# A change to a kernel

A Trainium2 kernel in raw Bass. Each change is traced through the code before it is run; then its result is given, and at the end why.

## The inputs

From the reference program:

~~~python
D_MODEL = 1024
BATCH = 1
SEQ = 256
DEPTH = 1
N_HEADS = 8
HEAD_DIM = 128
ATTN_WIDTH = N_HEADS * HEAD_DIM
ROPE_THETA = 10000.0
IDX_HEADS = 8
IDX_DIM = 64
IDX_TOPK_MAX = 256
Q_BLOCK = 32
SGU_GROUPS = 8
SGU_WIDTH = 1024
SGU_GROUP_DIM = SGU_WIDTH // SGU_GROUPS
CHUNK = 128
N_GROUPS = 4
EXPERTS_PER_GROUP = 8
N_EXPERTS = N_GROUPS * EXPERTS_PER_GROUP
TOP_K_INNER = 2
D_EXPERT = 256
NORM_EPS = 1e-6
SPLIT_SIZES = (ATTN_WIDTH, ATTN_WIDTH, ATTN_WIDTH,
               IDX_HEADS * IDX_DIM, IDX_DIM, IDX_HEADS,
               SGU_WIDTH, SGU_WIDTH,
               D_MODEL, D_MODEL)
D_IN_PROJ = sum(SPLIT_SIZES)
HEAD_DIM_2 = 64
A_HEADS = 4
B_HEADS = 4
C_HEADS = 8
C_KV_HEADS = 2
A_W = A_HEADS * HEAD_DIM_2
B_W = B_HEADS * HEAD_DIM_2
C_QW = C_HEADS * HEAD_DIM_2
C_KVW = C_KV_HEADS * HEAD_DIM_2
N_BRANCH = 3
IN_SIZES = (A_W, A_W, A_W, B_W, B_W, B_W, B_HEADS, C_QW, C_KVW, C_KVW, D_MODEL, D_MODEL, D_MODEL)
IN_COLS = sum(IN_SIZES)
MOBA_BLOCK = 256
def setup_inputs(seed=0):
    out = dict(first_inputs(seed))
    for name, value in second_inputs(seed + 1).items():
        if name != "x":
            out[name + "_2"] = value
    return out
def setup_inputs(seed=0):
    import zlib
    import numpy as np
    out = dict(_drawn_inputs(seed))
    spreads = {}
    factors = {'sgu_norm_g': 2.796,
     'b_router_group': 4.862,
     'b_router_expert': 3.831,
     'ln1_2': 2.712,
     'sinks_2': 5.041,
     'conv_b_2': 3.824,
     'ln2_2': 3.273}
    for name, (base, spread) in spreads.items():
        noise = np.random.default_rng([zlib.crc32(name.encode()), seed]).standard_normal(out[name].shape)
        drawn = base * np.exp(spread * noise) if base else spread * noise
        out[name] = __import__('jax').numpy.asarray(drawn.astype(out[name].dtype))
    for name, factor in factors.items():
        out[name] = (out[name] * factor).astype(out[name].dtype)
    return out
~~~

## The kernel

This version passes the check below. Parts that the changes do not touch are left out, as marked.

~~~python
import numpy as np
import concourse.bass as bass
from concourse import mybir
from contextlib import ExitStack
P = 128
S = 256
NT = S // P
D = 1024
KT = D // P
HEADS = 8
IDX_HEADS = 8
IDX_DIM = 64
SELECT = 64
# ... lines 14 to 17 left out
BANK = 512
# ... lines 19 to 24 stand in the diff
HD2 = 64
FFN_TILES = 22
FFN_UNITS = FFN_TILES // 2
WINDOW = 128
NEG = -1e30
# ... lines 30 to 32 left out
SKEW = P + S
# ... lines 34 to 49 left out
    rows = np.zeros((34, SKEW), np.float32)
# ... lines 51 to 61 left out
def schedule():
    units, steps = [], []
    def unit(name, i, fills, dmas=1):
        units.append({"name": name, "i": i, "dmas": dmas})
        n = len(units) - 1
        out = []
        for k, f in enumerate(fills):
            out.append({"op": "pj", "kind": name, "i": f, "unit": n, "first": k == 0})
        return out
    def at(kind, i=0):
        steps.append({"op": "at", "kind": kind, "i": i})
    at("vec", 0)
# ... lines 74 to 91 stand in the diff
        steps.extend(unit("su", u, [2 * u, 2 * u + 1]))
    steps.append({"op": "sgunorm"})
    at("sguw", 0)
    at("sguw", 1)
    gates = []
# ... lines 97 to 112 left out
    for u in range(2):
        steps.extend(unit("wa", u, [2 * u, 2 * u + 1]))
        steps.extend(unit("wb", u, [2 * u, 2 * u + 1]))
# ... lines 116 to 125 stand in the diff
    units_one = len(units)
    steps.extend(unit("kvc", 0, [0, 1], 2))
    at("cum")
    for h in range(HEADS_B):
# ... lines 130 to 138 stand in the diff
    heads = HEADS_A + HEADS_B + HEADS_C
# ... lines 140 to 149 left out
    steps.extend(unit("pab", 0, range(8), 2))
    steps.extend(unit("pc", 0, range(4), 2))
# ... lines 152 to 161 stand in the diff
        n = s.get("unit")
# ... lines 163 to 173 stand in the diff
    counts, where = {"pj": 0, "at": 0}, {}
# ... lines 175 to 187 left out
def two_blocks(nc, a, out):
# ... lines 189 to 192 left out
    units, units_one, steps, counts, where = schedule()
    ctx = ExitStack()
    with ctx:
        def sb(name, shape, dt=fp32):
            return ctx.enter_context(nc.sbuf_tensor(name, shape, dt))
        def sem(name):
            return ctx.enter_context(nc.semaphore(name))
# ... lines 200 to 211 left out
        x_hi = at_kib("x_hi", 104, [P, KT, S], r32)
        x_lo = at_kib("x_lo", 112, [P, KT, S], r32)
# ... lines 214 to 225 left out
        gate_sv = sv[:, :].rearrange("p (f t) -> p f t", t=S)
        down_hi = at_kib("down_hi", 152, [P, 2 * D], r32)
        gate_ga = at_kib("gate_ga", 160, [P, KT, S])
        sgu_bias = gate_ga[:, 4:8, :].rearrange("p f t -> p (f t)")
        down_lo = at_kib("down_lo", 160, [P, 2 * D], r32)
        w_router = at_kib("w_router", 152, [P, KT, P])
        router_hi = at_kib("router_hi", 156, [P, KT, P], r32)
        router_lo = at_kib("router_lo", 160, [P, KT, P], r32)
        router_rows = at_kib("router_rows", 164, [P, S])
        mreg = at_kib("mreg", 168, [P, NT * D])
        xs_tok = mreg[:, :].rearrange("p (t d) -> p t d", t=NT)
        merged = mreg[:, :].rearrange("p (f t) -> p f t", t=S)
# ... lines 238 to 251 left out
        merged2 = breg[:, 0:KT * S].rearrange("p (f t) -> p f t", t=S)
# ... lines 253 to 256 left out
        key_mask = breg[:, 9 * S:9 * S + 384]
        lp = at_kib("lp", 196, [P, 2, 384])
        ptb = at_kib("ptb", 199, [P, 2, 384])
        score, work = ptb[:, 0, :], ptb[:, 1, :]
        wi_rows = lp[0:IDX_HEADS, 0, 0:S]
        forget = [v_tok[:, 0, 640:D], v_tok[:, 1, 640:D], qk[:, 13 * S:13 * S + 384], qk[:, 13 * S + 384:16 * S]]
        ident = at_kib("ident", 202, [P, P])
        later = at_kib("later", 202.5, [P, P])
        tri = at_kib("tri", 203, [P, S])
# ... lines 266 to 279 left out
        m8 = cell(16)
# ... lines 281 to 283 left out
        rows_a, rows_b = qk[:, 0:P], qk[0:88, P:2 * P]
# ... lines 285 to 290 left out
        e_cell = [v_tok[:, 1, 64 * n:64 * n + 64].rearrange("p (t e) -> p t e", t=NT) for n in range(10)]
# ... lines 292 to 301 left out
        ps = ctx.enter_context(nc.psum_tensor("ps", [P, 8, BANK], fp32))
# ... lines 303 to 307 left out
        router_zero, rows_ready = sem("router_zero"), sem("rows_ready")
        x_in, vec_in, tab_in, misc_in, pos_in = sem("x_in"), sem("vec_in"), sem("tab_in"), sem("misc_in"), sem("pos_in")
        bias_out, bias_in, normf_in, lnf_in, out_done = sem("bias_out"), sem("bias_in"), sem("normf_in"), sem("lnf_in"), sem("out_done")
        pj_full, at_full = sem("pj_full"), sem("at_full")
        pj_free = [sem(f"pj_free{n}") for n in range(4)]
        at_free = [sem(f"at_free{n}") for n in range(4)]
        dve_done, act_done, pool_done = sem("dve_done"), sem("act_done"), sem("pool_done")
# ... lines 315 to 321 left out
        score_added, score_ready = sem("score_added"), sem("score_ready")
        causal_ready, picked, mask_ready = sem("causal_ready"), sem("picked"), sem("mask_ready")
        sgu_var, sgu_pow, sgu_normed = sem("sgu_var"), sem("sgu_pow"), sem("sgu_normed")
# ... lines 325 to 331 stand in the diff
        pick_ready, gate_pick_ready = sem("pick_ready"), sem("gate_pick_ready")
# ... lines 333 to 348 left out
            def step(self, ins):
                self.n += 1
                ins.then_inc(self.done, 1)
                self.eng.wait_ge(self.done, self.n)
# ... lines 353 to 358 left out
        def wait_read(eng, op, kind, i):
            n = where[kind, i]
            for b in range(4):
                if n >= b:
                    eng.wait_ge((pj_free if op == "pj" else at_free)[b], (n - b) // 4 + 1)
# ... lines 364 to 371 left out
        def parts(n, cols=UNIT):
            return [w[:, n % STAGES, 0:KT * UNIT // cols * cols].rearrange("p (k c) -> p k c", c=cols) for w in (w_hi, w_lo)]
# ... lines 374 to 377 left out
        def head2(h):
            if h < HEADS_A:
                return "a", h // 2, 2 + h // 2, h % 2, h * HD2, h
            if h < HEADS_A + HEADS_B:
                b = h - HEADS_A
                return "b", 4 + b // 2, 6 + b // 2, b % 2, 256 + b * HD2, b
            c = h - HEADS_A - HEADS_B
            return "c", 8 + c % 4, 12, c // 4, 512 + (c // 4) * HD2, HEADS_A + c
# ... lines 386 to 391 left out
        def _(eng):
# ... lines 393 to 399 left out
            def load(n):
# ... lines 401 to 429 left out
                elif name == "pab":
                    dst = staged(n).rearrange("p (k c) -> p k c", c=D)
                    eng.dma_start(dst[:, 0:2, :], a["w_pa_2"][0].rearrange("(k p) n -> p k n", p=P)).then_inc(full, 16)
                    eng.dma_start(dst[:, 2:4, :], a["w_pb_2"][0].rearrange("(k p) n -> p k n", p=P)).then_inc(full, 16)
                elif name == "pc":
                    dst = staged(n).rearrange("p (k c) -> p k c", c=D)
                    src = a["w_pc_2"][0].rearrange("(j k p) n -> j p k n", j=2, p=HD2)
                    for j in range(2):
                        eng.dma_start(dst[j * HD2:(j + 1) * HD2, :, :], src[j]).then_inc(full, 16)
# ... lines 439 to 444 stand in the diff
                load(n)
# ... lines 446 to 516 left out
        def _(eng):
# ... lines 518 to 523 left out
            def by_features(bank, c0, w, c, x=(x_hi, x_lo), f0=0, k0=0, kt=KT):
                for k in range(kt):
                    last = three(ps[:, bank, c0:c0 + S], [p[:, k0 + k, c:c + P] for p in w], [p[:, f0 + k, :] for p in x],
                                 k == 0, k == kt - 1)
                return last
# ... lines 529 to 533 left out
            def fill_pj(s):
                n, kind, i = s["n"], s["kind"], s["i"]
                bank = n % 4
# ... lines 537 to 548 stand in the diff
                    for m in range(2):
                        last = by_features(bank, m * S, w, ((i % 2) * 2 + m) * P)
# ... lines 551 to 587 left out
            def fill_at(s):
                n, kind, i = s["n"], s["kind"], s["i"]
                bank = 4 + n % 4
                at_wait_free(eng, n)
                if kind == "vec":
                    if i == 0:
                        eng.wait_ge(vec_in, 16 * 9)
                    src, r = ((rows_a, P), (rows_b, 88))[i]
                    last = eng.transpose(ps[:, bank, 0:r], src, ident[0:r, 0:r])
                elif kind == "wit":
# ... lines 598 to 607 stand in the diff
                elif kind == "score":
# ... lines 609 to 619 left out
                elif kind == "mix":
                    if i == 0:
                        eng.wait_ge(sgu_normed, 2)
                        wait_read(eng, "at", "sguw", 1)
                    for m in range(2):
                        g = 2 * i + m
                        for t in range(NT):
                            last = mm(ps[:, bank, m * S + t * P:m * S + (t + 1) * P], sv_tok[:, t, g * P:(g + 1) * P],
                                      sgu_wt[:, g, :], start=True, stop=True)
# ... lines 629 to 636 stand in the diff
                        _, qt, kt, half, _, _ = head2(i - HEADS)
                        rows = slice(half * HD2, half * HD2 + HD2)
# ... lines 639 to 645 left out
                elif kind == "av":
                    wait_read(eng, "at", "pt", i)
                    if i == 0:
                        wait_read(eng, "pj", "v", 3)
                    if i < HEADS:
                        o, v0, v1 = ps[:, bank, 0:S], v_tok[:, 0, i * P:(i + 1) * P], v_tok[:, 1, i * P:(i + 1) * P]
                    else:
                        _, _, _, half, c, _ = head2(i - HEADS)
                        o = ps[half * HD2:half * HD2 + HD2, bank, 0:S]
# ... lines 655 to 668 stand in the diff
                    for t in range(NT):
# ... lines 670 to 677 left out
            def norm(i):
                eng.wait_ge(xs_ready, NT * (i + 1))
                if i > 0:
                    for b in range(4):
                        fills = sum(1 for s in steps[:steps.index(cur)] if s["op"] == "pj" and s["n"] % 4 == b)
                        eng.wait_ge(pj_free[b], fills)
                for b in range(4):
                    for m in range(2):
                        for t in range(NT):
                            k = 2 * b + m
                            last = eng.transpose(ps[:, b, m * S + t * P:m * S + (t + 1) * P],
                                                 xs_tok[:, t, k * P:(k + 1) * P], ident[:, :])
# ... lines 690 to 705 stand in the diff
                passes = eng.value_load(npass_i[0:1, 0:1], min_val=1, max_val=S // CAP)
                with eng.Fori(0, passes) as r:
                    with eng.Fori(0, QUADS) as q:
# ... lines 709 to 750 left out
                        for half in range(2):
                            eng.wait_ge((y_a, y_b)[half], it + 2)
                            for t in range(NT):
                                last = mm(ps[:, 4 + 2 * t + half, :], spread[:, t * P:(t + 1) * P],
                                          y_slots[:, half * BANK:(half + 1) * BANK], start=False, stop=False,
# ... lines 756 to 766 stand in the diff
# ... lines 767 to 793 left out
            for cur in steps:
                if cur["op"] == "pj":
                    fill_pj(cur)
                elif cur["op"] == "at":
# ... lines 798 to 803 stand in the diff
                    ffn()
        @block.scalar
        def _(eng):
            act = eng.activation
# ... lines 808 to 820 stand in the diff
            eng.dma_start(sgu_raw, a["sgu_w"][0].rearrange("g t s -> t g s")).then_inc(misc_in, 16)
            eng.dma_start(sgu_bias, a["sgu_b"][0].rearrange("g t -> (g t)").unsqueeze(0).broadcast_to([P, D])).then_inc(misc_in, 16)
            eng.dma_start(b_router[:, 0:GROUPS], a["b_router_group"].broadcast_to([P, GROUPS])).then_inc(misc_in, 16)
            eng.dma_start(b_router[:, GROUPS:], a["b_router_expert"].broadcast_to([P, EXPERTS])).then_inc(misc_in, 16)
            eng.dma_start(b_f, a["b_f_2"].broadcast_to([P, HEADS_B])).then_inc(misc_in, 16)
# ... lines 826 to 830 left out
            def norm(i):
# ... lines 832 to 837 stand in the diff
                    for m in range(2):
                        k = 2 * b + m
                        act(x_hi[:, k, :], ps[:, b, m * S:(m + 1) * S], ACT.Copy, scale=vec[:, g0 + k:g0 + k + 1]).then_inc(xf_act, 1)
            def split(n, half):
                u = units[n]
                if half == 0:
                    eng.wait_ge(loaded[u["stage"]], u["loaded"])
                    if n >= STAGES:
                        eng.wait_ge(pj_full, units[n - STAGES]["read"])
                cols = slice(half * u["size"] // 2, (half + 1) * u["size"] // 2)
                act(w_hi[:, n % STAGES, cols], staged(n)[:, cols], ACT.Copy).then_inc(hi_ready, 1)
            def split_tiles(hi, src, f):
                act(hi[:, f:f + 2, :], src[:, f:f + 2, :], ACT.Copy).then_inc(act_split, 1)
# ... lines 851 to 931 left out
            def trig():
                eng.wait_ge(ang_ready, 1)
                act(sin_t, ang, ACT.Sin).then_inc(trig_ready, 1)
                eng.wait_ge(ang_ready, 2)
                act(cos_t, turns, ACT.Sin).then_inc(trig_ready, 1)
            def router():
                eng.wait_ge(router_exp, 1)
                act(g_cell[1], g_cell[0], ACT.Exp).then_inc(router_exp, 1)
                eng.wait_ge(router_exp, 3)
                act(one_cell[4], one_cell[3], ACT.Exp).then_inc(router_exp, 1)
# ... lines 942 to 979 left out
                def unit(u, p, more=True):
                    eng.wait_ge(ff_up, u + 1)
                    for m in range(4):
                        at = (m // 2) * FFN_TILES + m % 2
                        last = act(conv[:, p, m, :], ps[:, 2 * p + m // 2, (m % 2) * S:(m % 2 + 1) * S], ACT.Identity,
                                   bias=col(vec, C_CONVB + at, u), scale=col(vec, C_TAP2 + at, u))
                    last.then_inc(ff_tap, 1)
                    eng.wait_ge(ff_conv, u + 2)
                    act(silu_ff[:, p, :], conv[:, p, 0:2, :].rearrange("p m t -> p (m t)"), ACT.Silu).then_inc(ff_silu, 1)
                    eng.wait_ge(ff_act, u + 1)
                    act(act_hi[:, p, :, :].rearrange("p m t -> p (m t)"), silu_ff[:, p, :], ACT.Copy).then_inc(ff_act_hi, 1)
                    eng.wait_ge(ff_down_in[p], (u - p) * 8 + 16)
                    eng.wait_ge(ff_down, u + 1)
                    act(down_hi[:, :], ff_down_stage(p), ACT.Copy).then_inc(ffd_hi, 1)
                    if more:
                        ff_split_up(u + 2, p)
# ... lines 996 to 1005 left out
            for s in steps:
# ... lines 1007 to 1010 left out
                elif s["op"] == "ffsplit":
# ... lines 1012 to 1019 stand in the diff
                        router()
# ... lines 1021 to 1033 left out
        def _(eng):
            tt, ts, stt = eng.tensor_tensor, eng.tensor_scalar, eng.scalar_tensor_tensor
# ... lines 1036 to 1042 left out
            def norm(i):
                eng.wait_ge(pow_ready, i + 1 + (i >= 2))
                newton(rstd, ms, nwt)
                for t in range(NT):
                    ts(xs_tok[:, t, :], h_tok[:, t, :], rstd[:, t:t + 1], None, ALU.mult).then_inc(xs_ready, 1)
# ... lines 1048 to 1053 stand in the diff
                    stt(x_lo[:, k, :], ps[:, k // 2, (k % 2) * S:(k % 2 + 1) * S], vec[:, g0 + k:g0 + k + 1],
                        x_hi[:, k, :].bitcast(fp32),
                        ALU.mult, ALU.subtract).then_inc(xf_dve, 1)
            def split(n, half):
                u = units[n]
                eng.wait_ge(hi_ready, 2 * n + half + 1)
                cols = slice(half * u["size"] // 2, (half + 1) * u["size"] // 2)
                tt(w_lo[:, n % STAGES, cols], staged(n)[:, cols], w_hi[:, n % STAGES, cols].bitcast(fp32), ALU.subtract).then_inc(lo_ready, 1)
            splits = [0]
            def split_tiles(lo, src, hi, f):
                splits[0] += 1
                eng.wait_ge(act_split, splits[0] + (splits[0] > 8))
                tt(lo[:, f:f + 2, :], src[:, f:f + 2, :], hi[:, f:f + 2, :].bitcast(fp32), ALU.subtract).then_inc(dve_split, 1)
# ... lines 1067 to 1081 left out
            def angles():
                eng.wait_ge(pos_in, 32)
                pos_f = k_feat[:, 5, :]
                step(eng.tensor_copy(pos_f, pos_i))
                for k in range(2):
                    step(ts(ang[:, k, :], pos_f, freq[:, k:k + 1], None, ALU.mult))
                magic = 12582912.0
                step(ts(turns, ang, float(1 / (2 * np.pi)), magic, ALU.mult, ALU.add))
                step(ts(turns, turns, magic, None, ALU.subtract))
                two_pi = 2 * np.pi
                c1 = 6.28125
                c2 = float(np.float32(np.round((two_pi - c1) * 2 ** 17) / 2 ** 17))
                c3 = float(np.float32(two_pi - c1 - c2))
                flat = lambda x: x.rearrange("p k t -> p (k t)")
                for c in (c1, c2, c3):
                    step(stt(flat(ang), flat(turns), -c, flat(ang), ALU.mult, ALU.add))
                step(ts(ang, ang, -3.1415925, 3.1415925, ALU.max, ALU.min))
                eng.sem_inc(ang_ready, 1)
                step(stt(flat(turns), flat(ang), -1.0, flat(ang), ALU.mult, ALU.max))
                step(ts(turns, turns, -1.0, float(np.pi / 2), ALU.mult, ALU.add))
                eng.sem_inc(ang_ready, 1)
# ... lines 1103 to 1122 left out
            def evac_pj(s):
# ... lines 1124 to 1135 left out
                elif kind == "wa" or (kind == "pab" and i % 2 == 0):
                    eng.wait_ge(pj_full, n + 1)
                    j = i if kind == "wa" else i // 2
                    g, out = (gate_ga, merged) if kind == "wa" else (su, merged2)
                    if i == 0:
                        wait_read(eng, "pj", *(("gb", 3) if kind == "wa" else ("g2", 11)))
                    stt(out[:, 2 * j:2 * j + 2, :], g[:, 2 * j:2 * j + 2, :], 1.0, two, ALU.add, ALU.mult).then_inc(free, 1)
                elif kind in ("wb", "pab", "pc"):
# ... lines 1144 to 1156 stand in the diff
                    part = h_tok[:, t, hf * BANK:(hf + 1) * BANK]
                    step(stt(part, src, 0.5, part, ALU.mult, ALU.add))
                    eng.sem_inc(free, 1)
                    eng.sem_inc(h_ready, 1)
                elif kind == "router":
                    eng.wait_ge(pj_full, n + 1)
# ... lines 1163 to 1168 stand in the diff
                    step(tt(x.rearrange("p (t h) -> p t h", t=NT), src[:, 0:264].rearrange("p (t c) -> p t c", t=NT)[:, :, P:P + 4],
                            b_f.unsqueeze(1).broadcast_to([P, NT, HEADS_B]), ALU.add))
                    step(eng.tensor_copy(v_tok[:, :, 512:640], src[:, 0:264].rearrange("p (t c) -> p t c", t=NT)[:, :, 0:P]))
                    eng.sem_inc(free, 1)
                    step(stt(logf, x, -1.0, x, ALU.mult, ALU.max))
                    eng.sem_inc(exp_f, 1)
# ... lines 1175 to 1180 left out
            def router(src, free):
# ... lines 1182 to 1214 left out
                eng.sem_inc(sel_ready, 1)
# ... lines 1216 to 1220 left out
                step(tt(e_cell[5], first, wide(g1, EXPERTS), ALU.mult))
# ... lines 1222 to 1236 stand in the diff
            def evac_at(s):
                n, kind, i = s["n"], s["kind"], s["i"]
                src = ps[:, 4 + n % 4, :]
                free = at_free[n % 4]
                if kind == "relbias":
                    eng.wait_ge(at_full, n + 1)
                    step(eng.tensor_copy(rel_row, src[0:12, 0:SKEW]))
                    eng.sem_inc(free, 1)
                    eng.sem_inc(relrow_ready, 1)
                elif kind == "wit":
# ... lines 1247 to 1255 stand in the diff
                        lo, hi, o = ya_lo[:, i, :], ya_hi[:, i, :], src[:, 0:S]
                    else:
                        rows, f = out2(i - HEADS)
                        lo, hi, o = o2_lo[rows, f, :], o2_hi[rows, f, :], ps[rows, 4 + n % 4, 0:S]
                    tt(lo, o, hi.bitcast(fp32), ALU.subtract).then_inc(free, 1)
                elif kind == "score":
                    eng.wait_ge(at_free[n % 4], n // 4 + 1)
# ... lines 1263 to 1285 left out
                elif kind == "qk":
# ... lines 1287 to 1314 left out
                    eng.sem_inc(lmax_ready, 1)
                    eng.wait_ge(exp_done, i + 1)
                    if sink:
                        eng.wait_ge(esink_ready, 2 * (hc + 1))
# ... lines 1319 to 1326 stand in the diff
                    eng.sem_inc(free, 1)
                elif kind == "cumrow":
                    eng.wait_ge(at_full, n + 1)
                    stt(forget[i][:, 0:P], src[:, 0:P], cum[:, i:i + 1], later[:, :], ALU.subtract, ALU.add)
                    ts(forget[i][:, P:S], src[:, 0:P], cum[:, 4 + i:5 + i], None, ALU.subtract)
# ... lines 1332 to 1352 stand in the diff
                    eng.wait_ge(pj_free[n % 4], n // 4 + 1)
# ... lines 1354 to 1402 left out
                def unit(u, p, more=True):
                    eng.wait_ge(ff_tap, u + 1)
                    for d, tap in ((1, C_TAP1), (2, C_TAP0)):
                        for m in range(4):
                            w = col(vec, tap + (m // 2) * FFN_TILES + m % 2, u)
                            part = conv[:, p, m, d:S]
                            src = ps[:, 2 * p + m // 2, (m % 2) * S:(m % 2 + 1) * S - d]
                            last = stt(part, src, w, part, ALU.mult, ALU.add)
                        last.then_inc((ff_half, ff_conv)[d - 1], 1)
                        if d == 1:
                            eng.wait_ge(ff_half, u + 1)
                    eng.wait_ge(ff_silu, u + 1)
                    tt(silu_ff[:, p, :], silu_ff[:, p, :], conv[:, p, 2:4, :].rearrange("p m t -> p (m t)"),
                       ALU.mult).then_inc(ff_act, 1)
                    eng.wait_ge(ff_act_hi, u + 1)
                    flat = lambda x: x[:, p, :, :].rearrange("p m t -> p (m t)")
                    tt(flat(act_lo), silu_ff[:, p, :], flat(act_hi).bitcast(fp32), ALU.subtract).then_inc(ff_act_lo, 1)
                    eng.wait_ge(ffd_hi, u + 1)
                    tt(down_lo[:, :], ff_down_stage(p), down_hi[:, :].bitcast(fp32), ALU.subtract).then_inc(ffd_lo, 1)
                    if more:
                        ff_split_up(u + 2, p)
# ... lines 1424 to 1439 left out
            def last_norm():
# ... lines 1441 to 1443 left out
                for t in range(NT):
                    stt(xs_tok[:, t, :], h_tok[:, t, :], rstd[:, t:t + 1], wide_g, ALU.mult, ALU.mult).then_inc(y_ready, 1)
            for s in steps:
# ... lines 1447 to 1450 left out
                elif s["op"] == "ffsplit":
# ... lines 1452 to 1465 stand in the diff
                    moe()
# ... lines 1467 to 1473 left out
        def _(eng):
# ... lines 1475 to 1494 left out
            for s in steps:
# ... lines 1496 to 1500 left out
                elif kind in ("kiwi", "qi", "q", "k"):
# ... lines 1502 to 1507 left out
                    dst = ki_feat
                    if kind != "kiwi":
                        to = {"qi": qi_feat, "q": q_feat, "k": k_feat}[kind]
                        dst = to[:, 2 * i:2 * i + 2, :].rearrange("p f t -> p (f t)")
                    eng.tensor_tensor(dst, ra, rb, ALU.add).then_inc(rope_added, 1)
                    ropes += 1
                elif kind == "relbias":
                    eng.wait_ge(relrow_ready, 1)
# ... lines 1516 to 1525 stand in the diff
                elif s["op"] == "sgunorm":
                    eng.wait_ge(sgu_var, 1)
                    eng.tensor_tensor(rstd, ms, half_neg, ALU.pow).then_inc(sgu_pow, 1)
                elif kind == "qk":
                    c = (i % 2) * 2
                    eng.wait_ge(rinv_ready, i + 1)
# ... lines 1532 to 1549 stand in the diff
    nc = _bacc.Bacc("TRN2", target_bir_lowering=False, num_devices=1)
# ... lines 1551 to 1559 left out
~~~

## The check

Each version is built for the chip and then run in the instruction-level simulator with its race detector on. The run must end, and the outputs must be finite and agree with the reference within bounds. A version can fail by a data race, a semaphore race, a deadlock, NaN or inf, wrong values, a read of memory that it has not written, or a refusal by the build. The simulator fills memory that was never written with NaN and refuses most reads of bytes that still belong to an earlier tile.

## Change 1, to the kernel above

~~~diff
--- before.py
+++ after.py
@@ -19,6 +19,7 @@
 UNIT = 512
 STAGES = 2
 QUAD = 4
+TOPK_ROUNDS = SELECT // 8
 CAP = P // QUAD
 QUADS = EXPERTS // QUAD
 HEADS_A, HEADS_B, HEADS_C = 4, 4, 8
@@ -74,18 +75,20 @@
     at("vec", 1)
     steps.append({"op": "norm", "i": 0})
     steps.extend(unit("kiwi", 0, [0], 3))
+    steps.extend(unit("qi", 0, [0, 1]))
     at("wit")
-    steps.extend(unit("qi", 0, [0, 1]))
     at("relbias")
     steps.extend(unit("q", 0, [0, 1]))
     for h in range(IDX_HEADS):
         at("score", h)
-    steps.append({"op": "topk"})
-    steps.extend(unit("q", 1, [2, 3]))
-    for u in range(2):
-        steps.extend(unit("k", u, [2 * u, 2 * u + 1]))
-    for u in range(2):
-        steps.extend(unit("v", u, [2 * u, 2 * u + 1]))
+    fills = unit("q", 1, [2, 3])
+    for name in ("k", "v"):
+        for u in range(2):
+            fills += unit(name, u, [2 * u, 2 * u + 1])
+    for n, fill in enumerate(fills):
+        if n < TOPK_ROUNDS:
+            steps.append({"op": "topk", "i": n})
+        steps.append(fill)
     for u in range(2):
         steps.extend(unit("sv", u, [2 * u, 2 * u + 1]))
     for u in range(2):
@@ -116,10 +119,10 @@
     for u in range(2):
         steps.extend(unit("wo", u, [2 * u, 2 * u + 1]))
     steps.append({"op": "splitrouter"})
+    steps.append({"op": "residual"})
     steps.append({"op": "norm", "i": 1})
-    steps.append({"op": "pj", "kind": "router", "i": 0, "unit": None, "first": False})
-    at("logits")
-    at("rank")
+    for kind in ("router", "logits", "rank"):
+        steps.append({"op": "pj", "kind": kind, "i": 0, "unit": None, "first": False})
     steps.append({"op": "moe"})
     steps.append({"op": "between"})
     steps.append({"op": "norm", "i": 2})
@@ -130,9 +133,7 @@
         at("cumrow", h)
     steps.extend(unit("qka", 0, [0, 1]))
     steps.extend(unit("vaqb", 0, [0, 1]))
-    steps.extend(unit("kbvb", 0, [0, 1]))
-    steps.extend(unit("qc", 0, [0, 1], 2 * KT))
-    gates = []
+    gates = unit("kbvb", 0, [0, 1]) + unit("qc", 0, [0, 1], 2 * KT)
     for g in range(3):
         for u in range(2):
             gates += unit("g2", 2 * g + u, [4 * g + 2 * u, 4 * g + 2 * u + 1])
@@ -152,10 +153,11 @@
     for u in range(2):
         steps.extend(unit("wo2", u, [2 * u, 2 * u + 1]))
     steps.append({"op": "ffsplit"})
+    steps.append({"op": "residual"})
     steps.append({"op": "norm", "i": 3})
     steps.append({"op": "ffn"})
     steps.append({"op": "last"})
-    seen, spread_out = {}, [{"op": "split", "unit": 0, "half": half} for half in range(2)]
+    seen, spread_out = {}, []
     for s in steps:
         if s["op"] == "norm" and s["i"] == 2:
             spread_out += [{"op": "split", "unit": units_one, "half": half} for half in range(2)]
@@ -163,11 +165,12 @@
         if n is not None and n + 1 not in (units_one, len(units)):
             fills = sum(1 for x in steps if x.get("unit") == n)
             k = seen[n] = seen.get(n, 0) + 1
-            if k <= 2:
-                spread_out.append({"op": "split", "unit": n + 1, "half": k - 1})
+            for half in range(2):
+                if k == half + 1 or (k == 1 and fills == 1):
+                    spread_out.append({"op": "split", "unit": n + 1, "half": half})
+            if s["kind"] == "kiwi":
+                spread_out.append({"op": "trig"})
             spread_out.append(s)
-            if fills == 1:
-                spread_out.append({"op": "split", "unit": n + 1, "half": 1})
         else:
             spread_out.append(s)
     steps = spread_out
@@ -325,7 +328,7 @@
         sguw_masked, mixed = sem("sguw_masked"), sem("mixed")
         lmax_ready, exp_done, rinv_ready = sem("lmax_ready"), sem("exp_done"), sem("rinv_ready")
         p_normed, av_hi = sem("p_normed"), sem("av_hi")
-        gated, merged_ready, h_ready = sem("gated"), sem("merged_ready"), sem("h_ready")
+        gated, pab_added, merged_ready, h_ready = sem("gated"), sem("pab_added"), sem("merged_ready"), sem("h_ready")
         router_exp, sel_ready, npass_ready = sem("router_exp"), sem("sel_ready"), sem("npass_ready")
         pos_updated = sem("pos_updated")
         moe_in = [sem(f"moe_in{n}") for n in range(3)]
@@ -439,6 +442,13 @@
             x_view = a["x"][0].rearrange("(t p) d -> p t d", p=P)
             for t in range(NT):
                 eng.dma_start(h_tok[:, t, :], x_view[:, t, :]).then_inc(x_in, 16)
+            conv_w = a["conv_w_2"][0].rearrange("w (f p) -> w f p", p=P)
+            rows = [(rows_a[0:8], a["norm1_g"][0]), (rows_a[8:16], a["sgu_norm_g"][0]), (rows_a[16:24], a["norm2_g"][0]),
+                    (rows_a[24:32], a["ln1_2"][0]), (rows_a[32:40], a["ln2_2"][0]), (rows_a[40:84], a["conv_b_2"][0])]
+            for dst, src in rows:
+                eng.dma_start(dst, src.rearrange("(f p) -> f p", p=P)).then_inc(vec_in, 16)
+            for dst, w in ((rows_a[84:128], 0), (rows_b[0:44], 1), (rows_b[44:88], 2)):
+                eng.dma_start(dst, conv_w[w]).then_inc(vec_in, 16)
             for n in range(units_one):
                 if n >= STAGES:
                     eng.wait_ge(lo_ready, 2 * (n - STAGES + 1))
@@ -537,12 +547,24 @@
                 if s["first"]:
                     eng.wait_ge(lo_ready, 2 * (s["unit"] + 1))
                 pj_wait_free(eng, n)
+                if s["unit"] is not None:
+                    w = parts(s["unit"], {"kiwi": 256, "kvc": 260, "pab": D, "pc": D}.get(kind, UNIT))
                 if kind == "router":
                     eng.wait_ge(router_done, 1)
-                    by_features(bank, 0, (router_hi, router_lo), 0).then_inc(pj_full, 1)
-                    return
-                w = parts(s["unit"], {"kiwi": 256, "kvc": 260, "pab": D, "pc": D}.get(kind, UNIT))
-                if kind == "kiwi":
+                    last = by_features(bank, 0, (router_hi, router_lo), 0)
+                elif kind == "logits":
+                    eng.wait_ge(rows_ready, 2)
+                    for t in range(NT):
+                        last = eng.transpose(ps[:, bank, 36 * t:36 * t + 36], router_rows[0:36, t * P:(t + 1) * P], ident[0:36, 0:36])
+                elif kind == "rank":
+                    eng.wait_ge(sel_ready, 1)
+                    for t in range(NT):
+                        for j in range(t + 1):
+                            mm(ps[:, bank, 32 * t:32 * t + 32], tri[:, (t - j) * P:(t - j + 1) * P], e_cell[0][:, j, :],
+                               start=(j == 0), stop=(j == t))
+                    for j in range(NT):
+                        last = mm(ps[:, bank, 64:96], tri[:, P:S], e_cell[0][:, j, :], start=(j == 0), stop=(j == 1))
+                elif kind == "kiwi":
                     by_features(bank, 0, w, 0)
                     last = by_features(bank, S, w, P)
                 elif kind in ("qi", "q", "k", "su", "ga", "gb", "g2", "qka", "qc"):
@@ -598,10 +620,6 @@
                     eng.wait_ge(rows_ready, 1)
                     for t in range(NT):
                         last = eng.transpose(ps[:, bank, 8 * t:8 * t + 8], wi_rows[:, t * P:(t + 1) * P], ident[0:8, 0:8])
-                elif kind == "logits":
-                    eng.wait_ge(rows_ready, 2)
-                    for t in range(NT):
-                        last = eng.transpose(ps[:, bank, 36 * t:36 * t + 36], router_rows[0:36, t * P:(t + 1) * P], ident[0:36, 0:36])
                 elif kind == "relbias":
                     eng.wait_ge(tab_in, 16 * 3)
                     last = mm(ps[0:12, bank, 0:SKEW], rel_lhs, bucket, start=True, stop=True)
@@ -629,8 +647,8 @@
                 elif kind == "qk":
                     if i == 0:
                         eng.wait_ge(rope_added, 11)
-                    if i == HEADS:
-                        wait_read(eng, "pj", "qc", 1)
+                    if i in (HEADS, HEADS + HEADS_A, HEADS + HEADS_A + HEADS_B):
+                        wait_read(eng, "pj", {"a": "vaqb", "b": "kbvb", "c": "qc"}[head2(i - HEADS)[0]], 1)
                     if i < HEADS:
                         q, k = q_feat[:, i, :], k_feat[:, i, :]
                     else:
@@ -655,14 +673,6 @@
                         v0, v1 = v_tok[:, 0, c:c + HD2], v_tok[:, 1, c:c + HD2]
                     mm(o, v0, ptb[:, i % 2, 0:S], start=True, stop=False)
                     last = mm(o[:, P:S], v1, ptb[:, i % 2, S:384], start=False, stop=True)
-                elif kind == "rank":
-                    eng.wait_ge(sel_ready, 1)
-                    for t in range(NT):
-                        for j in range(t + 1):
-                            mm(ps[:, bank, 32 * t:32 * t + 32], tri[:, (t - j) * P:(t - j + 1) * P], e_cell[0][:, j, :],
-                               start=(j == 0), stop=(j == t))
-                    for j in range(NT):
-                        last = mm(ps[:, bank, 64:96], tri[:, P:S], e_cell[0][:, j, :], start=(j == 0), stop=(j == 1))
                 elif kind == "cum":
                     eng.wait_ge(logf_ready, 1)
                     lf = logf.rearrange("p (t h) -> p t h", t=NT)
@@ -690,16 +700,16 @@
                     last.then_inc(norm_tr, 1)
                 eng.wait_ge(xf_dve, KT * (i + 1))
             def residual_into_psum():
+                for b in range(4):
+                    fills = sum(1 for s in steps[:steps.index(cur)] if s["op"] == "at" and s["n"] % 4 == b)
+                    eng.wait_ge(at_free[b], fills)
+                before = sum(1 for s in steps[:steps.index(cur)] if s.get("kind") in ("wo", "wo2"))
+                eng.wait_ge(h_ready, before)
                 for t in range(NT):
                     for hf in range(2):
                         mm(ps[:, 4 + 2 * t + hf, :], ident[:, :], h_tok[:, t, hf * BANK:(hf + 1) * BANK],
                            start=True, stop=False, skip_group_check=True)
             def moe():
-                for b in range(4):
-                    fills = sum(1 for s in steps[:steps.index(cur)] if s["op"] == "at" and s["n"] % 4 == b)
-                    eng.wait_ge(at_free[b], fills)
-                eng.wait_ge(h_ready, 4)
-                residual_into_psum()
                 for primed in (y_a, y_b, act_ready, actf_ready, spread_full, scattered):
                     eng.sem_inc(primed, 1)
                 eng.wait_ge(npass_ready, 1)
@@ -756,11 +766,6 @@
                                           skip_group_check=True)
                         last.then_inc(scattered, 1)
             def ffn():
-                for b in range(4):
-                    fills = sum(1 for s in steps[:steps.index(cur)] if s["op"] == "at" and s["n"] % 4 == b)
-                    eng.wait_ge(at_free[b], fills)
-                eng.wait_ge(h_ready, 8)
-                residual_into_psum()
                 for primed in (ff_conv, ff_down):
                     eng.sem_inc(primed, 1)
                 def up(u, p):
@@ -798,6 +803,8 @@
                     fill_at(cur)
                 elif cur["op"] == "norm":
                     norm(cur["i"])
+                elif cur["op"] == "residual":
+                    residual_into_psum()
                 elif cur["op"] == "moe":
                     moe()
                 elif cur["op"] == "ffn":
@@ -808,13 +815,6 @@
             chain = Chain(eng, act_done)
             eng.dma_start(pos_i, a["positions"][0:1, :].broadcast_to([P, S])).then_inc(pos_in, 16)
             eng.dma_start(freq, a["c_freq"]).then_inc(pos_in, 16)
-            conv_w = a["conv_w_2"][0].rearrange("w (f p) -> w f p", p=P)
-            rows = [(rows_a[0:8], a["norm1_g"][0]), (rows_a[8:16], a["sgu_norm_g"][0]), (rows_a[16:24], a["norm2_g"][0]),
-                    (rows_a[24:32], a["ln1_2"][0]), (rows_a[32:40], a["ln2_2"][0]), (rows_a[40:84], a["conv_b_2"][0])]
-            for dst, src in rows:
-                eng.dma_start(dst, src.rearrange("(f p) -> f p", p=P)).then_inc(vec_in, 16)
-            for dst, w in ((rows_a[84:128], 0), (rows_b[0:44], 1), (rows_b[44:88], 2)):
-                eng.dma_start(dst, conv_w[w]).then_inc(vec_in, 16)
             eng.dma_start(rel_lhs[0:32], a["rel_bias_2"]).then_inc(tab_in, 16)
             eng.dma_start(rel_lhs[32:34], a["c_masked"]).then_inc(tab_in, 16)
             eng.dma_start(bucket, a["c_bucket"]).then_inc(tab_in, 16)
@@ -832,6 +832,8 @@
                 square_sums(*((x_in, 16 * NT), (h_ready, 4), (between_ready, NT), (h_ready, 8))[i])
                 g0 = (C_G1, C_G2, C_LN1, C_LN2)[i]
                 if i == 0:
+                    split(0, 0)
+                    split(0, 1)
                     eng.wait_ge(vec_ready, 2)
                 for b in range(4):
                     eng.wait_ge(norm_tr, 4 * i + b + 1)
@@ -1012,8 +1014,8 @@
                     ff_split_up(0, 0)
                 elif s["op"] == "norm":
                     norm(s["i"])
-                    if s["i"] == 0:
-                        trig()
+                elif s["op"] == "trig":
+                    trig()
                 elif s["op"] == "pj":
                     evac_pj(s)
                     if s["kind"] == "router":
@@ -1048,6 +1050,8 @@
                 g0 = (C_G1, C_G2, C_LN1, C_LN2)[i]
                 if i == 0:
                     vectors()
+                    split(0, 0)
+                    split(0, 1)
                 for k in range(KT):
                     if k % 2 == 0:
                         eng.wait_ge(xf_act, KT * i + k + 2)
@@ -1144,13 +1148,18 @@
                     eng.wait_ge(pj_full, n + 1)
                     j = i // 2 if kind == "pab" else i
                     g = gate_ga if kind == "pc" else gate_sv
-                    step(stt(g[:, 2 * j:2 * j + 2, :], g[:, 2 * j:2 * j + 2, :], 1.0, two, ALU.add, ALU.mult))
+                    part = slice(2 * j, 2 * j + 2)
+                    step(stt(g[:, part, :], g[:, part, :], 1.0, two, ALU.add, ALU.mult))
                     eng.sem_inc(free, 1)
-                    eng.sem_inc(gated, 1)
-                    if kind == "wb":
-                        split_tiles(x_lo, merged, x_hi, 2 * j)
-                    elif kind == "pc":
-                        split_tiles(x_lo, merged2, x_hi, 2 * j)
+                    if kind == "pab":
+                        eng.sem_inc(gated, 1)
+                        return
+                    if kind == "pc":
+                        eng.wait_ge(pab_added, j + 1)
+                    m = merged if kind == "wb" else merged2
+                    step(tt(m[:, part, :], m[:, part, :], g[:, part, :], ALU.add))
+                    eng.sem_inc(merged_ready, 1)
+                    split_tiles(x_lo, m, x_hi, 2 * j)
                 elif kind in ("wo", "wo2"):
                     eng.wait_ge(pj_full, n + 1)
                     t, hf = i % 2, i // 2
@@ -1163,6 +1172,11 @@
                     step(eng.tensor_copy(router_rows[0:36, :], ps[0:36, n % 4, 0:S]))
                     eng.sem_inc(free, 1)
                     eng.sem_inc(rows_ready, 1)
+                elif kind == "logits":
+                    eng.wait_ge(pj_full, n + 1)
+                    router(src, free)
+                elif kind == "rank":
+                    ranks(n)
                 elif kind == "kvc" and i == 0:
                     eng.wait_ge(pj_full, n + 1)
                     x = cum
@@ -1222,15 +1236,15 @@
                 step(tt(e_cell[6], second, wide(g2, EXPERTS), ALU.mult))
                 step(tt(e_cell[6], e_cell[5], e_cell[6], ALU.add))
             def ranks(n):
-                src = ps[:, 4 + n % 4, :]
+                src = ps[:, n % 4, :]
                 far = 4096.0
                 flat = lambda x: x.rearrange("p t e -> p (t e)")
                 step(ts(flat(e_cell[7]), flat(e_cell[0]), far, far + 1.0, ALU.mult, ALU.subtract))
-                eng.wait_ge(at_full, n + 1)
+                eng.wait_ge(pj_full, n + 1)
                 step(tt(flat(e_cell[7]), flat(e_cell[7]), src[:, 0:64], ALU.add))
                 most = one_cell[10][:, 0:1]
                 step(eng.tensor_reduce(most, src[:, 64:96], X, ALU.max))
-                eng.sem_inc(at_free[n % 4], 1)
+                eng.sem_inc(pj_free[n % 4], 1)
                 step(ts(npass_i, most, float(CAP - 1), None, ALU.add))
                 step(ts(npass_i, npass_i, CAP.bit_length() - 1, None, ALU.logical_shift_right))
                 eng.sem_inc(npass_ready, 1)
@@ -1247,9 +1261,6 @@
                     eng.wait_ge(at_full, n + 1)
                     step(eng.tensor_copy(wi, src[:, 0:16].rearrange("p (t h) -> p t h", t=NT)))
                     eng.sem_inc(free, 1)
-                elif kind == "logits":
-                    eng.wait_ge(at_full, n + 1)
-                    router(src, free)
                 elif kind == "av":
                     eng.wait_ge(av_hi, i + 1)
                     if i < HEADS:
@@ -1319,8 +1330,6 @@
                         step(tt(sums[:, c:c + 2], sums[:, c:c + 2], esink[:, c:c + 2], ALU.add))
                     step(eng.reciprocal(rinv[:, c:c + 2], sums[:, c:c + 2]))
                     eng.sem_inc(rinv_ready, 1)
-                elif kind == "rank":
-                    ranks(n)
                 elif kind == "cum":
                     eng.wait_ge(at_full, n + 1)
                     step(eng.tensor_copy(cum, src[:, 0:8]))
@@ -1332,21 +1341,21 @@
                     step(stt(forget[i][:, S:384], src[:, P:S], cum[:, 4 + i:5 + i], later[:, :], ALU.subtract, ALU.add))
                     eng.sem_inc(free, 1)
                     eng.sem_inc(forget_ready, 1)
-            def topk():
-                eng.sem_inc(score_ready, 1)
-                eng.wait_ge(causal_ready, 1)
-                for r in range(SELECT // 8):
-                    for t, (c0, c1) in enumerate(((0, P), (P, 384))):
-                        src = (score if r == 0 else work)[:, c0:c1]
-                        last = eng.max(m8[:, 8 * t:8 * t + 8], src)
-                    step(last)
-                    for t, (c0, c1) in enumerate(((0, P), (P, 384))):
-                        src = (score if r == 0 else work)[:, c0:c1]
-                        last = eng.match_replace(work[:, c0:c1], m8[:, 8 * t:8 * t + 8], src, -3e38)
-                    step(last)
-                step(ts(key_mask, work, -2e38, None, ALU.is_le))
-                step(ts(key_mask, key_mask, 1.0, -NEG, ALU.subtract, ALU.mult))
-                eng.sem_inc(picked, 1)
+            def topk(r):
+                if r == 0:
+                    eng.sem_inc(score_ready, 1)
+                    eng.wait_ge(causal_ready, 1)
+                src = score if r == 0 else work
+                for t, (c0, c1) in enumerate(((0, P), (P, 384))):
+                    last = eng.max(m8[:, 8 * t:8 * t + 8], src[:, c0:c1])
+                step(last)
+                for t, (c0, c1) in enumerate(((0, P), (P, 384))):
+                    last = eng.match_replace(work[:, c0:c1], m8[:, 8 * t:8 * t + 8], src[:, c0:c1], -3e38)
+                step(last)
+                if r == TOPK_ROUNDS - 1:
+                    step(ts(key_mask, work, -2e38, None, ALU.is_le))
+                    step(ts(key_mask, key_mask, 1.0, -NEG, ALU.subtract, ALU.mult))
+                    eng.sem_inc(picked, 1)
             def sgunorm():
                 for f in range(4):
                     n = where["sv", f]
@@ -1452,14 +1461,14 @@
                     ff_split_up(0, 0)
                 elif s["op"] == "norm":
                     norm(s["i"])
-                    if s["i"] == 0:
-                        angles()
+                elif s["op"] == "trig":
+                    angles()
                 elif s["op"] == "pj":
                     evac_pj(s)
                 elif s["op"] == "at":
                     evac_at(s)
                 elif s["op"] == "topk":
-                    topk()
+                    topk(s["i"])
                 elif s["op"] == "sgunorm":
                     sgunorm()
                 elif s["op"] == "moe":
@@ -1516,10 +1525,11 @@
                     eng.dma_start(bias_rows, rel_row.unsqueeze(1).broadcast_to([12, P, SKEW])).then_inc(bias_out, 16)
                     eng.wait_ge(misc_in, 16 * 6)
                     select(sgu_raw, sgu_raw, ALU.is_ge, 0.0, 0, [[0, 8], [-1, P]], 1).then_inc(sguw_masked, 1)
-                elif s["op"] == "topk":
+                elif s["op"] == "topk" and i == 0:
                     eng.wait_ge(score_ready, 1)
                     step(select(score[:, 0:P], score[:, 0:P], ALU.is_ge, NEG, 0, [[-1, P]], 1))
                     select(score[:, P:384], score[:, P:384], ALU.is_ge, NEG, P, [[-1, S]], 1).then_inc(causal_ready, 1)
+                elif s["op"] == "topk" and i == TOPK_ROUNDS - 1:
                     eng.wait_ge(picked, 1)
                     step(select(key_mask[:, 0:P], key_mask[:, 0:P], ALU.is_ge, NEG, 0, [[-1, P]], 1))
                     select(key_mask[:, P:384], key_mask[:, P:384], ALU.is_ge, NEG, P, [[-1, S]], 1).then_inc(mask_ready, 1)
@@ -1532,18 +1542,13 @@
                     eng.tensor_scalar(lp[:, i % 2, 0:P], lp[:, i % 2, 0:P], rinv[:, c:c + 1], None, ALU.mult)
                     eng.tensor_scalar(lp[:, i % 2, P:384], lp[:, i % 2, P:384], rinv[:, c + 1:c + 2], None,
                                       ALU.mult).then_inc(p_normed, 1)
-                elif kind == "wb":
-                    eng.wait_ge(gated, i + 1)
-                    part = slice(2 * i, 2 * i + 2)
-                    eng.tensor_tensor(merged[:, part, :], merged[:, part, :], gate_sv[:, part, :], ALU.add).then_inc(merged_ready, 1)
-                    if i == 3:
-                        eng.wait_ge(merged_ready, 4)
-                        eng.memset(w_router[:, :, :], 0.0).then_inc(router_zero, 1)
-                elif kind == "pc":
-                    part = slice(2 * i, 2 * i + 2)
-                    eng.wait_ge(gated, 4 + 4 + i + 1)
-                    step(eng.tensor_tensor(merged2[:, part, :], merged2[:, part, :], gate_sv[:, part, :], ALU.add))
-                    eng.tensor_tensor(merged2[:, part, :], merged2[:, part, :], gate_ga[:, part, :], ALU.add).then_inc(merged_ready, 1)
+                elif kind == "wb" and i == 3:
+                    eng.wait_ge(merged_ready, 4)
+                    eng.memset(w_router[:, :, :], 0.0).then_inc(router_zero, 1)
+                elif kind == "pab" and i % 2 == 1:
+                    part = slice(i - 1, i + 1)
+                    eng.wait_ge(gated, i // 2 + 1)
+                    eng.tensor_tensor(merged2[:, part, :], merged2[:, part, :], gate_sv[:, part, :], ALU.add).then_inc(pab_added, 1)
 def kernel(**inputs):
     import concourse.bacc as _bacc
     from concourse.bass_utils import run_bass_kernel_spmd as _run
~~~

### Trace

1. Hunks in order.
- `TOPK_ROUNDS` = 64 // 8 = 8.
- `schedule`: `wit` moves behind `qi`; `topk` becomes eight steps among the `q`/`k`/`v` fills.
- A `residual` step goes in before norm 1 and before norm 3; `logits` and `rank` become `pj` steps (banks 0-3).
- `kbvb` and `qc` join `gates`.
- Splits: unit 0's leave the list; a one-fill unit gets both halves ahead of its fill; `trig` is a step.
- New semaphore `pab_added`.
- Nine `vec_in` loads move from the scalar queue to the sync queue.
- `fill_pj`/`fill_at`: `router`, `logits`, `rank` rearranged; `qk` gets three waits.
- `residual_into_psum` takes over the waits of `moe` and `ffn`, banks 4-7, reading `h_tok`.
- Scalar and vector `norm(0)` call `split(0, 0)` and `split(0, 1)`.
- Vector: `wb` and `pc` do their own adds into `merged`/`merged2`; `ranks` uses `pj_free`; `topk(r)`.
- GpSimd: `topk` first and last round; `wb` keeps only the memset; odd `pab` adds into `merged2`.

2. Top-k rounds. The fills are 2 + 4 + 4 = 10, so rounds 0..7 stand before q2, q3, k0, k1, k2, k3, v0, v1. Round 0 increments `score_ready`, waits for `causal_ready`, and reads `score`; rounds 1..7 read `work`. Both `max` calls precede `step(last)`, then both `match_replace` calls, then `step(last)`; VectorE is strict FIFO by the Trainium skill's tensor page, and the last instruction's completion is waited for. Does an evacuation between rounds overwrite `m8` or `work`? `work` is in `ptb`, and no printed evacuation of q, k or v writes there; the left-out ones cannot be judged. Round 7 increments `picked`, and GpSimd waits for it at `i == TOPK_ROUNDS - 1`. No cycle shows in step order.

3. Splits. Unit 0 is split inside `norm(0)`: scalar waits only for `loaded`, vector for `hi_ready` 1 and 2. Kiwi has one fill, so `k == half + 1 or (k == 1 and fills == 1)` gives halves 0 and 1 of unit 1 before it. Two-fill units give half 0 at fill 1 and half 1 at fill 2; `pab` adds nothing from fill 3 on. The order on `hi_ready` stays 1, 2, 3, 4, as `2 * n + half + 1` needs. Scalar's wait on `units[n - STAGES]["read"]` names fills already earlier in the list. `vec_in` still gets nine increments of 16, and PE waits for `16 * 9`. Closed.

4. Router chain. `w` is formed only where `s["unit"] is not None`, and the three new branches do not use it. `rank` is evacuated by `ranks(n)`, which reads `ps[:, n % 4, :]`, waits for `pj_full` n + 1 and increments `pj_free[n % 4]`; bank and semaphore agree. `logits` passes `src` and `free` of `evac_pj`; the definitions are left out, yet the `kvc` and `wo2` branches use both names in that sense. The transposes of `logits` write `ps[:, bank, 36 * t:...]` in fp32, as before.

5. Block two order. Gates are now 2 + 2 + 12 = 16 fills for 16 heads. Lines 140 to 149, which deal them out, are left out. The waits match the tiles: `head2` gives b query tiles 4-5 and key tiles 6-7, c query tiles 8-11; the new waits at i = 8, 12, 16 name `vaqb`, `kbvb`, `qc` fill 1. If the dealer puts one fill per head, kbvb is complete by head 1 and qc by head 3, before heads 4 and 8. Nothing printed contradicts that.

6. Merges. For `wb`, vector steps the gate product, then `step(tt(m..., g..., ALU.add))`, then `merged_ready`. `merged` was written earlier on the same FIFO by `wa`, with stepped instructions after it. GpSimd's memset of `w_router` waits for `merged_ready` 4, after all four reads of `gate_sv`. For odd `pab`, `gated` reaches 1, 2, 3, 4 and GpSimd waits for `i // 2 + 1` = 1, 2, 3, 4. `pc` j waits for `pab_added` j + 1 before reading `merged2`. Four and four `merged_ready` increments remain. Closed by `eng.wait_ge(pab_added, j + 1)`.

7. First residual. `steps.index(cur)` looks up `{"op": "residual"}`; the first such dict is this one. `before` counts `wo` fills: two units of two, so 4, and PE waits for `h_ready` 4. Banks 4-7 are guarded by the `at` fills up to here, and no `at` step stands between this and `moe`, since `logits` and `rank` left those banks. Right for block one.

8. Second residual. Is `cur` found at its own place? `list.index` compares by equality, and the second step is also `{"op": "residual"}`. The printed numbering initialises `counts` for `pj` and `at` only; nothing printed adds a distinguishing key to `residual`. The call therefore returns the index of the first residual. `norm` steps differ by `i`, and the former callers `moe` and `ffn` were single steps; this one is not.

9. Consequence with numbers. `steps[:steps.index(cur)]` ends before norm 1, so `before` = 4 again in place of 8. `h_ready` passed 4 before the first residual, so the wait passes at once. The `at_free` counts are also block one's. Does something else hold PE? The preceding PE work is the four `wo2` fills; `ffsplit` has no branch in the printed part of the PE loop. `pj_wait_free` for `wo2` fills concerns earlier fills of the same banks, and four consecutive fills use four different banks, so none of those waits covers a `wo2` evacuation.

10. The conflicting accesses. For the last `wo2` fill vector waits for `pj_full`, then runs `step(stt(part, src, 0.5, part, ALU.mult, ALU.add))` into `h_tok`, and only then increments `h_ready`. PE, right after issuing that fill, runs `mm(ps[:, 4 + 2 * t + hf, :], ident[:, :], h_tok[:, t, hf * BANK:...])` over all four quarters of `h_tok`. The later `xs_ready` wait in norm 3 comes after these reads. The Trainium skill's overview says engines run in parallel and synchronise only through semaphores; here none links the write to the read.

11. Is the stale `at_free` count a second fault? The `wo2` fills need splits of `merged2`, which need `pc`, which reads the av outputs, so the evacuations of banks 4-7 are ordered by data. That part closes; the `h_tok` part does not. If the read won, the FFN residual would also lack part of the `wo2` update.

12. Weighing. The unordered PE read of `h_tok` against VectorE's `wo2` writes follows from equal dicts and holds on every schedule. Wrong values would be the consequence without a detector, but the race is met first. Left-out dealing of gates and evacuations is the lesser uncertainty. Forecast: a data race on `h_tok` at the second `residual`.

Verdict before the run: it fails with a data race (chance of passing: 6 in 100).

### Result

The version failed with a data race.

~~~text
RaceCondition: Single-core race (core 0)
READ(h_tok_53) without proper synchronization with prior op WRITE(h_tok_53) which is DVE instruction #577, but this READ is only synchronized with DVE instructions through #575.
Prior Instruction I-6990 : DVE TensorScalarPtr wait:S[pj_full]>=83 out=[dt.float32@h_tok_53_set+512:[[2048, 128], [1, 512]]] in=[dt.float32@ps_set+1024:[[4096, 128], [1, 512]], 0.5, dt.float32@h_tok_53_set+512:[[2048, 128], [1, 512]]] op0=AluOpType.mult reverse0=False op1=AluOpType.add reverse1=False apply_transpose=False is_tensor_scalar_addr=False is_scalar_tensor_tensor=True is_tensor_tensor_scan=False negate_second_output=False  update:S[dve_done]++1
Current Instruction I-4402 :  PE Matmult out=[dt.float32@ps_set+2560:[[4096, 128], [1, 512]]] in=[dt.float32@h_tok_53_set+512:[[2048, 128], [1, 512]], dt.float32@ident_81_set:[[128, 128], [1, 128]]] start_tensor_calc=True stop_tensor_calc=False tile_size=(128, 128) tile_position=(0, 0) 
~~~

## Trying a fix

Steps 8 to 10 hold. The READ of `h_tok` at +512 into `ps` +2560 is the residual for `t` 0, `hf` 1, unordered after DVE #577, the `wo2` update of that quarter. Distinct keys on the two `residual` steps make every `steps.index(cur)` count correct.

~~~diff
--- before.py
+++ after.py
@@ -120,5 +120,5 @@
         steps.extend(unit("wo", u, [2 * u, 2 * u + 1]))
     steps.append({"op": "splitrouter"})
-    steps.append({"op": "residual"})
+    steps.append({"op": "residual", "i": 0})
     steps.append({"op": "norm", "i": 1})
     for kind in ("router", "logits", "rank"):
@@ -154,5 +154,5 @@
         steps.extend(unit("wo2", u, [2 * u, 2 * u + 1]))
     steps.append({"op": "ffsplit"})
-    steps.append({"op": "residual"})
+    steps.append({"op": "residual", "i": 1})
     steps.append({"op": "norm", "i": 3})
     steps.append({"op": "ffn"})
~~~

The second lookup now ends before its own step, so `before` is 8 and PE waits for all eight `h_ready` increments, and the `at_free` counts include block two. Those are the counts `ffn` used before. The new key should be harmless, since the printed branches test `op` or `kind` first. The main risk is a later race in the FFN part, which the first error could have hidden. Chance of passing: 88 in 100.

The patched version passed the check.

The pass confirms that distinct dicts order the second residual's reads. The keys cure the fault, keep the change and add only the omitted waits. The forecast's "the counts `ffn` used before" is right for `h_ready` 8, but the old `at_free` counts included `logits` and `rank`, now `pj` fills. The `"i": 0` half was not tested alone, and the second key alone would differ already. The patched version was not run on a chip.

## Why change 1 failed

Rule, from the code: `steps.index(cur)` compares by equality and returns the first equal dict, so steps that look up their own place this way must not be equal; a differing key is one way to ensure that. Before change 1 the lookup stood in `moe` and `ffn`, each a single step, and `ffn` had the literal `eng.wait_ge(h_ready, 8)`.

A chip would be exposed too: the Trainium skill's overview says engines synchronize only through semaphores, so the matmul could read `h_tok` before its `wo2` update. Not run.

The trace in hindsight. Step 8 decided it, with step 9's count of 4 against 8 and step 10's `h_tok` pair. Step 9 weighed only `pj_wait_free` and omitted the `lo_ready` wait, which likely covers the first `wo2` evacuation; of step 10's four quarters, the first is thus likely protected. The write named is the third fill's, not the last fill's used as the example. Step 5's dealing of gates, step 2's evacuations and step 8's numbering rest on left-out lines. The patched version keeps the rest of the change, so those doubts close for this check. The `at_free` count that step 11 found harmless is also correct in it.

To carry over. When a block that looks up its own position with `list.index` becomes a step used twice, check that the step dicts differ, and recompute the wait counts for the second use.
